# A change to a kernel

A Trainium2 kernel in Tile. Each change is traced through the code before it is run; then its result is given, and at the end why.

## The inputs

From the reference program:

~~~python
D_MODEL = 1024
BATCH = 1
SEQ = 2048
DEPTH = 1
DEC_BATCH = 8
DEC_SEQ = 1
PAST_LEN = 16384
PAGE_SIZE = 128
EPS = 1e-6
D_LRU = D_MODEL
LRU_BLOCKS = 8
LRU_BW = D_LRU // LRU_BLOCKS
LRU_C = 8.0
CONV_W = 4
GLA_HEADS = 4
GLA_DV = D_MODEL // GLA_HEADS
GLA_DK = GLA_DV // 2
GLA_RANK = 16
GLA_TAU = 16.0
GLA_CHUNK = 64
D_GLA = GLA_HEADS * GLA_DV
D_MIX = D_LRU + D_GLA
IN_SIZES = (D_LRU, D_LRU, GLA_HEADS * GLA_DK, GLA_HEADS * GLA_DK, D_GLA, GLA_RANK, D_GLA)
D_IN = sum(IN_SIZES)
SPLITS = [int(s) for s in np.cumsum(IN_SIZES)[:-1]]
kernel_name = "hymba_rglru_gla_adaln_step"
_drawn_inputs = setup_inputs
def setup_inputs(seed: int = 0) -> dict:
    key = jax.random.key(seed)
    ks = jax.random.split(key, 24)
    nrm = lambda k, s, sc: jax.random.normal(k, s, jnp.float32) * sc
    u = jax.random.uniform(ks[14], (DEPTH, D_LRU), jnp.float32, 0.9, 0.999)
    s = u ** (1.0 / LRU_C)
    lru_lambda = jnp.log(s) - jnp.log1p(-s)
    return {
        "x_prompt": nrm(ks[0], (BATCH, SEQ, D_MODEL), 1.0),
        "x_sample": nrm(ks[1], (DEC_BATCH, DEC_SEQ, D_MODEL), 1.0),
        "state_lru_h": nrm(ks[2], (DEPTH, DEC_BATCH, D_LRU), 0.5),
        "state_lru_conv": nrm(ks[3], (DEPTH, DEC_BATCH, CONV_W - 1, D_LRU), 1.0),
        "state_gla": nrm(ks[4], (DEPTH, DEC_BATCH, GLA_HEADS, GLA_DK, GLA_DV), 1.0),
        "c_prompt": nrm(ks[5], (BATCH, D_MODEL), 1.0),
        "c_sample": nrm(ks[6], (DEC_BATCH, D_MODEL), 1.0),
        "g_norm": 1.0 + nrm(ks[7], (DEPTH, D_MODEL), 0.02),
        "w_ada": nrm(ks[8], (DEPTH, D_MODEL, 3 * D_MODEL), 0.5 * D_MODEL ** -0.5),
        "b_ada": nrm(ks[9], (DEPTH, 3 * D_MODEL), 0.02),
        "w_in": nrm(ks[10], (DEPTH, D_MODEL, D_IN), D_MODEL ** -0.5),
        "conv_w": nrm(ks[11], (DEPTH, CONV_W, D_LRU), CONV_W ** -0.5),
        "conv_b": nrm(ks[12], (DEPTH, D_LRU), 0.02),
        "w_gate_x": nrm(ks[13], (DEPTH, LRU_BLOCKS, LRU_BW, LRU_BW), LRU_BW ** -0.5),
        "b_gate_x": nrm(ks[15], (DEPTH, D_LRU), 0.02),
        "w_gate_a": nrm(ks[16], (DEPTH, LRU_BLOCKS, LRU_BW, LRU_BW), LRU_BW ** -0.5),
        "b_gate_a": nrm(ks[17], (DEPTH, D_LRU), 0.02),
        "lru_lambda": lru_lambda,
        "w_gla_g2": nrm(ks[18], (DEPTH, GLA_RANK, GLA_HEADS * GLA_DK), GLA_RANK ** -0.5),
        "b_gla_g2": nrm(ks[19], (DEPTH, GLA_HEADS * GLA_DK), 0.02),
        "g_gla_norm": 1.0 + nrm(ks[20], (DEPTH, GLA_HEADS, GLA_DV), 0.02),
        "w_out": nrm(ks[21], (DEPTH, D_MIX, D_MODEL), D_MIX ** -0.5),
        "g_final": 1.0 + nrm(ks[22], (D_MODEL,), 0.02),
    }
def setup_inputs(seed=0):
    import zlib
    import numpy as np
    out = dict(_drawn_inputs(seed))
    spreads = {}
    factors = {'b_gate_x': 8.0, 'b_gate_a': 8.0, 'b_gla_g2': 5.926, 'g_gla_norm': 8.0, 'g_final': 2.796}
    for name, (base, spread) in spreads.items():
        noise = np.random.default_rng([zlib.crc32(name.encode()), seed]).standard_normal(out[name].shape)
        drawn = base * np.exp(spread * noise) if base else spread * noise
        out[name] = __import__('jax').numpy.asarray(drawn.astype(out[name].dtype))
    for name, factor in factors.items():
        out[name] = (out[name] * factor).astype(out[name].dtype)
    return out
~~~

## The kernel

This version passes the check below. Parts that the changes do not touch are left out, as marked.

~~~python
import heapq
from contextlib import ExitStack, contextmanager
import concourse.bass as bass
import concourse.tile as tile
from concourse import mybir
from concourse._compat import with_exitstack
F32 = mybir.dt.float32
F32R = mybir.dt.float32r
I32 = mybir.dt.int32
AF = mybir.ActivationFunctionType
OP = mybir.AluOpType
P = 128
D = 1024
KT = D // P
T = 2048
TH = T // 2
NS = 8
H = 4
DK = 128
DV = 256
RANK = 16
EPS = 1e-6
# ... lines 23 to 25 left out
NROW = 46
KM = 16
PAD, PAD_XP, PAD_WO = 16, 32, 32
SEGS = (((0, 512), (512, 512)), ((0, 384), (384, 384), (768, 264)))
HEADS = (3, 0, 1, 2)
LRU_TILES = ((0,), (1, 2), (3, 4), (5, 6, 7))
def dram(ap, off, pattern):
    return bass.AP(tensor=ap.tensor, offset=ap.offset + off, ap=pattern)
@with_exitstack
def hybrid_kernel(ctx, tc, i, o):
    nc = tc.nc
    V, S, G, PE, SP = nc.vector, nc.scalar, nc.gpsimd, nc.tensor, nc.sync
    const = ctx.enter_context(tc.tile_pool(name="const", bufs=1))
    dpool = ctx.enter_context(tc.tile_pool(name="dpool", bufs=1, space=bass.MemoryType.DRAM))
    psum = ctx.enter_context(tc.tile_pool(name="psum", bufs=1, space=bass.MemoryType.PSUM))
    def acc():
        return psum.tile([P, 512], F32, tag="acc", name="acc", bufs=4)
    def tps():
        return psum.tile([P, 512], F32, tag="tp", name="tp", bufs=2)
    mixd = dpool.tile([16, P, 16, P], F32, tag="mixd", name="mixd")
    gated = dpool.tile([P, 256], F32, tag="gated", name="gated")
    vsd = dpool.tile([H, NS, DV], F32, tag="vsd", name="vsd")
    ident = const.tile([P, P], F32, name="ident")
    p1 = ExitStack()
    cp = p1.enter_context(tc.tile_pool(name="cp", bufs=1))
    hnp = p1.enter_context(tc.tile_pool(name="hnp", bufs=1))
    wp = p1.enter_context(tc.tile_pool(name="wp", bufs=2))
    xp = p1.enter_context(tc.tile_pool(name="xp", bufs=2))
    xp.tile([P, PAD_XP], F32, name="pad", bufs=1)
    jp = xp.tile([P, 512], I32, tag="f512", name="jp")[:, :P]
    G.iota(jp, pattern=[[1, P]], base=0, channel_multiplier=-1)
    V.tensor_scalar(ident, jp, 0.0, None, op0=OP.is_equal)
    stT = const.tile([P, KT, 20], F32, name="stT")
    mixs = const.tile([P, 16, NS], F32, name="mixs")
    sel4 = const.tile([P, NS], F32, name="sel4")
    sel2 = const.tile([P, 2, NS], F32, name="sel2")
# ... lines 62 to 64 left out
    mask = cp.tile([P, 1, P], F32, name="mask")
    V.tensor_scalar(mask[:, 0], jp, 0.0, None, op0=OP.is_ge)
    jc = cp.tile([P, 1], I32, name="jc")
    V.tensor_copy(jc, jp[:, 0:1])
    am = cp.tile([P, 4, P], F32, name="am")
    V.memset(am, 0.0)
    amh = cp.tile([P, 4, P], F32R, name="amh")
    aml = cp.tile([P, 4, P], F32R, name="aml")
    vecT = cp.tile([P, KT, NROW], F32, name="vecT")
    sc = cp.tile([P, KT, 32], F32, tag="sc", name="sc")
    V.memset(sc, 0.0)
    Gm = cp.tile([P, KT, 9], F32, name="Gm")
    Sh = cp.tile([P, KT, 9], F32, name="Sh")
    gsc = cp.tile([P, KT], F32, name="gsc")
    hbx = cp.tile([P, KT], F32, name="hbx")
    hba = cp.tile([P, KT], F32, name="hba")
    lc2 = cp.tile([P, KT], F32, name="lc2")
    lc4 = cp.tile([P, KT], F32, name="lc4")
    St = [cp.tile([P, DV], F32, name=f"S{h}") for h in range(H)]
    xac = cp.tile([P, KT, 3], F32, name="xac")
    hc = cp.tile([P, KT], F32, name="hc")
    g2s = cp.tile([P, H * DK], F32R, name="g2s")
# ... lines 87 to 89 left out
    def in_order():
        traced = nc.cur_bb.bb.instructions
        before = {id(x) for x in traced}
        yield
        for x in list(traced):
            if id(x) in before or x.engine == SP.engine:
                continue
            if x.engine in last:
                tc.add_manual_dep(x, last[x.engine].name, mybir.DependencyInfo(
                    mybir.DependencyClass.NoSync, mybir.DependencyReason.DATA), reason="in_order")
            last[x.engine] = x
    def rsqrt(pool, out, ss, n, rows, scale):
        y = pool.tile([P, 16], F32, tag="rs_y", name="rs_y", bufs=1)[:rows, :n]
        t = pool.tile([P, 16], F32, tag="rs_t", name="rs_t", bufs=1)[:rows, :n]
        x = pool.tile([P, 16], F32, tag="rs_x", name="rs_x", bufs=1)[:rows, :n]
        V.tensor_scalar(x, ss, scale, EPS, op0=OP.mult, op1=OP.add)
        V.tensor_scalar(t.bitcast(I32), x.bitcast(I32), 1, None, op0=OP.logical_shift_right)
        V.tensor_scalar(y.bitcast(I32), t.bitcast(I32), -1, 0x5F3759DF, op0=OP.mult, op1=OP.add)
        for it in range(3):
            V.tensor_tensor(t, y, y, op=OP.mult)
            V.scalar_tensor_tensor(t, t, -0.5, x, op0=OP.mult, op1=OP.mult)
            V.scalar_tensor_tensor(out if it == 2 else y, t, 1.5, y, op0=OP.add, op1=OP.mult)
    gls = hnp.tile([P, TH + NS], F32R, name="gls")
    for c in (0, 512, TH + NS - 512):
        S.copy(gls[:, c:c + 512], am)
    hnp.tile([P, PAD], F32, name="pad")
    hh = hnp.tile([P, KT, TH + 64], F32R, name="hh")
    hl = hnp.tile([P, KT, TH + 64], F32R, name="hl")
    def square_sum(pool, out, x, m, n, tag="f512"):
        junk = pool.tile([P, 1024], mybir.dt.bfloat16, tag=tag, name="junk", bufs=2)
        S.activation(junk[:m, :n], x, AF.Square, accum_out=out)
    def squares(pool, xt, m=P, tag="f512", ss=None, j0=0):
        if ss is None:
            ss = pool.tile([P, 4], F32, tag="ss", name="ss", bufs=2)
        for j, x in enumerate(xt, j0):
            square_sum(pool, ss[:m, j:j + 1], x[:m], m, D, tag)
        return ss
    def scales(pool, ss, n, m=P):
        rs = pool.tile([P, 4], F32, tag="rs", name="rs", bufs=2)
        rsqrt(pool, rs[:m, :n], ss[:m, :n], n, m, 1.0 / D)
        return rs
    def times(xt, rs, m=P, j0=0):
        for j, x in enumerate(xt, j0):
            V.tensor_scalar(x[:m], x[:m], rs[:m, j:j + 1], None, op0=OP.mult)
    def normalize(pool, xt, m=P, tag="f512"):
        times(xt, scales(pool, squares(pool, xt, m, tag), len(xt), m), m)
    def modulate(xt, g, kts):
        c = slice(g * 256, (g + 1) * 256)
        for k2 in range(kts[0], kts[1], 2):
            pt = tps().rearrange("p (k t) -> p k t", k=2)
            f = xp.tile([P, 2, 256], F32, tag="f512", name="hnf")
# ... lines 141 to 148 left out
    def turn(xt, k):
        pt = tps()
        for m, kt in enumerate(k):
            for j, x in enumerate(xt):
                PE.transpose(pt[:, (m * len(xt) + j) * P:(m * len(xt) + j + 1) * P], x[:, kt * P:(kt + 1) * P], ident)
        return pt
    def apply(pt, t0, k, m):
        c = slice(t0 * P, (t0 + m) * P)
        f = xp.tile([P, 512], F32, tag="f512", name="hnf")
        w = m * P
        for j, kt in enumerate(k):
            S.activation(f[:, j * w:(j + 1) * w], pt[:, j * w:(j + 1) * w], AF.Identity,
                         scale=Gm[:, kt, 8:9], bias=Sh[:, kt, 8:9])
        h, l = [y[:, k[0]:k[-1] + 1, c] for y in (hh, hl)]
        f = f.rearrange("p (k t) -> p k t", t=w)
        G.tensor_scalar(h, f, 1.0, 0.0, op0=OP.mult, op1=OP.add)
        V.tensor_tensor(l, f, h.bitcast(F32), op=OP.subtract)
    def hn_load(g):
        xt = []
        for j in range(2):
            q = 2 * g + j
            if q in (0, 1, 7):
                x = xp.tile([P, TH + NS], F32, tag="xt", name="xt")[:, :D]
            elif q == 2:
                x = gp.tile([P, D], F32, tag="on", name="xo")
            else:
                x = gp.tile([P, D], F32, tag="vh" if q < 5 else "vl", name="xv", bufs=2)
            t0 = TH + q * P
            SP.dma_start(x, i["x_prompt"][0, t0:t0 + P])
            xt.append(x)
        normalize(xp, xt)
        return xt
    fs = cp.tile([P, KT, NS], F32, name="fs")
    def modulate_samples(pool, xn):
        pt = tps()[:, :64].rearrange("p (k b) -> p k b", b=NS)
        for kt in range(KT):
            PE.transpose(pt[:, kt], xn[:NS, kt * P:(kt + 1) * P], ident[:NS, :NS])
        V.tensor_tensor(fs, pt, Gm[:, :, :NS], op=OP.mult)
        V.tensor_tensor(fs, fs, Sh[:, :, :NS], op=OP.add)
    def hn_sample():
        c = slice(TH, TH + NS)
        V.tensor_copy(hh[:, :, c], fs)
        V.tensor_tensor(hl[:, :, c], fs, hh[:, :, c].bitcast(F32), op=OP.subtract)
    parts = {}
    stores, splits = [], []
    def weights(col, n, k0=0, nk=KT, samples=False, both=None, later=False):
        q = 48 if n == DV else 0
        c = slice(q, q + nk * n)
        if both is None:
            both = wp.tile([P, 2, 1088], F32R, tag="w", name="w", bufs=3)
        hi, lo = [both[:, j, c].rearrange("p (k n) -> p k n", n=n) for j in range(2)]
        known = (col, k0) in parts
        raw = None
        if samples or not known:
            raw = wp.tile([P, 1088], F32, tag="wr", name="wr")[:, :nk * n].rearrange("p (k n) -> p k n", n=n)
            SP.dma_start(raw, i["w_in"][0, k0 * P:(k0 + nk) * P, col:col + n].rearrange("(k p) n -> p k n", p=P))
        split = [lambda: S.copy(hi, raw),
                 lambda: V.tensor_tensor(lo, raw, hi.bitcast(F32), op=OP.subtract)]
        if known:
            SP.dma_start(both[:, :, c].bitcast(F32), parts[col, k0])
        else:
            splits.extend(split)
            if not later:
                split_parts()
            parts[col, k0] = dpool.tile([P, 2, nk * n], F32, tag=f"w{col}_{k0}", name="parts")
            stores.append((parts[col, k0], both[:, :, c].bitcast(F32)))
            if not later:
                store_parts()
        return hi, lo, raw
    def split_parts(n=2):
        for _ in range(n):
            splits.pop(0)()
    def store_parts():
        while stores:
            SP.dma_start(*stores.pop(0))
    def value_weights(h, samples):
        n = DV + (RANK if h == HEADS[0] else 0)
        return [weights(V0 + h * DV, n, k0, 4, samples) for k0 in (0, 4)]
    drips = []
    def drip():
        if drips:
            drips.pop(0)()
    def value_mm(ps, c, w, n, kts):
        for kt in range(*kts):
            hi, lo, _ = w[kt // 4]
            PE.matmul(ps, hh[:, kt, c], hi[:, kt % 4], start=kt == 0, stop=False)
            PE.matmul(ps, hh[:, kt, c], lo[:, kt % 4], start=False, stop=False)
            PE.matmul(ps, hl[:, kt, c], hi[:, kt % 4], start=False, stop=kt == KT - 1)
            if kt % 2:
                drip()
    begun = {}
    def begin_values(tts, kts):
        for tt in tts:
            if tt not in begun:
                begun[tt] = acc()
            value_mm(begun[tt][:, :DV + RANK], slice(tt * P, (tt + 1) * P), wv0, DV + RANK, kts)
    stx = ExitStack()
    st = stx.enter_context(tc.tile_pool(name="start", bufs=1))
    def x_pair(n):
        x = st.tile([P, 2, D], F32, tag=f"x{n % 2}", name="x")
        return [x[:, 0], x[:, 1]]
    xt0 = x_pair(0) + x_pair(1)
    def load_x(t):
        SP.dma_start(xt0[t], i["x_prompt"][0, t * P:(t + 1) * P])
    crow = st.tile([P, D], F32, tag="crow", name="crow")[:9]
    rows = st.tile([NROW, D], F32, tag="rows", name="rows")
    g2r = st.tile([48, 512], F32, name="g2r")
    bsc = st.tile([P, KT], F32, name="bsc")
    def load_rows(q, rws):
        for r, n, w, src in rws:
            q.dma_start(rows[r:r + n, :w], src)
    def vectors(a, b):
        pv = tps().rearrange("p (k r) -> p k r", r=64)
        for kt in range(KT):
            PE.transpose(pv[:, kt, :b], rows[:b, kt * P:(kt + 1) * P], ident[:b, :b])
        V.tensor_copy(vecT[:, :, a:b], pv[:, :, a:b])
    def constants():
# ... lines 266 to 268 left out
        la = st.tile([P, KT], F32, name="la")
        lb = st.tile([P, KT], F32, name="lb")
# ... lines 271 to 274 left out
        V.tensor_tensor(la, lb, la, op=OP.subtract)
        V.tensor_scalar(lc2, la, 4.0, None, op0=OP.mult)
        V.tensor_scalar(lc4, la, -2.0, None, op0=OP.mult)
    def rank_weights():
        g2h = st.tile([48, 512], F32R, name="g2h")
        ml = st.tile([P, 2], F32, name="ml")
        V.tensor_scalar(ml[:, 0:1], jc, -float(RANK), None, op0=OP.is_le)
        V.tensor_scalar(ml[:, 1:2], jc, -2.0 * RANK, None, op0=OP.is_gt)
        V.tensor_tensor(ml[:, 0:1], ml[:, 0:1], ml[:, 1:2], op=OP.mult)
        V.tensor_scalar(ml[:, 1:2], ml[:, 0:1], -1.0, 1.0, op0=OP.mult, op1=OP.add)
        V.tensor_copy(g2h, g2r)
        V.tensor_tensor(g2r, g2r, g2h.bitcast(F32), op=OP.subtract)
        V.tensor_scalar(g2r, g2r, ml[:48, 0:1], None, op0=OP.mult)
        V.scalar_tensor_tensor(g2s[:48], g2h.bitcast(F32), ml[:48, 1:2], g2r, op0=OP.mult, op1=OP.add)
    with tc.tile_pool(name="ada", bufs=1, side="right") as ap:
        wa = []
        def load_ada(c, kts=(0, 4)):
            for kt in kts:
                for n in range(2):
                    w = ap.tile([P, 4, 256], F32, tag="wada", name="wada", bufs=8)
                    SP.dma_start(w, dram(i["w_ada"], kt * P * 3 * D + n * D + c * 256,
                                         [[3 * D, P], [P * 3 * D, 4], [1, 256]]))
                    wa.append(w)
# ... lines 298 to 321 left out
        pa = psum.tile([P, 4, P], F32, tag="kv", name="pa", bufs=1)
        def ada(c, kts):
            for kt in range(*kts):
                for q in range(2):
                    for n in range(2):
                        g = 2 * q + n
                        PE.matmul(pa[32 * g:32 * g + 32, c], sc[:, kt],
                                  wa[4 * c + kt // 4 * 2 + n][:, kt % 4, q * P:(q + 1) * P],
                                  start=kt == 0, stop=kt == KT - 1)
        def ada_end(c):
            ar = st.tile([P, P], F32, tag="ar", name="ar", bufs=2)
            V.tensor_copy(ar, pa[:, c])
            pt = psum.tile([P, 512], F32, tag="o", name="pt", bufs=1)[:, :P]
            PE.transpose(pt, ar, ident)
            pt = pt.rearrange("p (k n r) -> p k n r", k=2, n=2)
            k = slice(2 * c, 2 * c + 2)
            V.tensor_tensor(Sh[:, k], pt[:, :, 0, :9], vecT[:, k, R_BADA:R_BADA + 1].to_broadcast([P, 2, 9]), op=OP.add)
            V.tensor_tensor(Gm[:, k], pt[:, :, 1, :9], bsc[:, k, None].to_broadcast([P, 2, 9]), op=OP.add)
            V.tensor_tensor(Gm[:, k], Gm[:, k], vecT[:, k, R_GN:R_GN + 1].to_broadcast([P, 2, 9]), op=OP.mult)
# ... lines 341 to 377 left out
    xt0 = [None] * 4 + [xp.tile([P, TH + NS], F32, tag="xt", name="xt")[:, :D] for t in range(2)] + x_pair(1)
# ... lines 379 to 382 left out
    wkq0.append(weights(Q0 + HEADS[0] * DK, DK, both=st.tile([P, 2, D], F32R, tag="x0", name="wq"), later=True))
    xsr = st.tile([P, D], F32, tag="crow", name="xsr")
# ... lines 385 to 389 left out
        def evict(tt, ps):
            hi, lo = vh[tt // 4][:, tt % 4], vl[tt // 4][:, tt % 4]
            S.copy(hi, ps[:, :DV])
            V.tensor_tensor(lo, ps[:, :DV], hi.bitcast(F32), op=OP.subtract)
            return low_rank(ps[:, DV:n], slice(0, P), tt * P, st)
        def second(g, u):
            x = xt0[4 + 2 * g:6 + 2 * g]
            apply(turn(x, (2 * u, 2 * u + 1)), 4 + 2 * g, (2 * u, 2 * u + 1), 2)
        def pair(a, kts):
            for kt in range(*kts):
                for tt in (a, a + 1):
                    if tt not in begun:
                        begun[tt] = acc()
                    value_mm(begun[tt][:, :n], slice(tt * P, (tt + 1) * P), wv0, n, (kt, kt + 1))
# ... lines 404 to 412 left out
            def middle():
                rs = scales(st, ss, 2)
                for f in ranks:
                    f()
                times(xt0[4:6], rs)
                split_parts()
# ... lines 419 to 440 left out
        def rest():
            for f in ranks:
                f()
        return v, prep, rest
    gpx = ExitStack()
    gp = gpx.enter_context(tc.tile_pool(name="gp", bufs=1, side="right", reuse_waits="tile"))
    lp = None
    def open_lp():
        nonlocal lp
        stx.close()
        lp = p1.enter_context(tc.tile_pool(name="lp", bufs=1, reuse_waits="tile"))
    def project(w, c0, n, mid=None):
        hi, lo, _ = w
        ps = acc()
# ... lines 455 to 464 left out
    def spill(y, ct, half, c0, n):
        npr = min(n, TH - c0)
        t0 = (half * TH + c0) // P
        (G if half == 1 and ct in LRU_TILES[3][1:] else S).dma_start(
            mixd[t0:t0 + npr // P, :, ct].rearrange("t p c -> p t c"),
            y[:, :npr].rearrange("p (t c) -> p t c", c=P))
        if npr < n:
            V.tensor_copy(mixs[:, ct, :NS], y[:, npr:n])
    pend = []
    clock = [0, 0]
    def after(units, fn, gla=False):
        clock[1] += 1
        heapq.heappush(pend, (clock[0] + units, clock[1], fn, gla))
    def tick(units=1.0):
        clock[0] += units
        while pend and pend[0][0] <= clock[0]:
            heapq.heappop(pend)[2]()
    def flush():
        while pend:
            heapq.heappop(pend)[2]()
    def flush_gla():
        while any(e[3] for e in pend):
            e = min(e for e in pend if e[3])
            pend.remove(e)
            heapq.heapify(pend)
            e[2]()
    def ada_gate():
        pg = acc()
        def step(kt):
            ws = [xp.tile([P, TH + NS], F32, tag="xt", name="xt")[:, :D] for _ in range(2)]
            for n, w in enumerate(ws):
                SP.dma_start(w, i["w_ada"][0, (kt + n) * P:(kt + n + 1) * P, 2 * D:])
            def mm():
                for n in (1, 0):
                    for g in range(4):
                        PE.matmul(pg[32 * g:32 * g + 32, :256], sc[:, kt + n], ws[n][:, g * 256:(g + 1) * 256],
                                  start=kt == 0 and n == 1, stop=kt == KT - 2 and n == 0)
                if kt + 2 < KT:
                    step(kt + 2)
                else:
                    gr = xp.tile([P, 512], F32, tag="f512", name="gr")[:, :256]
                    S.copy(gr, pg[:, :256])
                    SP.dma_start(gated, gr)
            after(3, mm)
        step(0)
    def low_rank(src, r, t0, pool=None):
        m = r.stop - r.start
        g48 = (pool or gp).tile([P, 48], F32R, tag="g48", name="g48", bufs=4 if pool else 2)
# ... lines 513 to 516 left out
        def turn48():
            if q == 0:
                pt48[0] = tps()
            PE.transpose(pt48[0][:48, q * P:q * P + m], g48[r].bitcast(F32), ident[r, r])
            if q == 3 or t0 == TH:
                V.tensor_copy(gls[:48, t0 - q * P:t0 + m], pt48[0][:48, :q * P + m])
        return turn48
    pt48 = [None]
    def sample_values(h, w, n):
        n4 = n // 4
        vs = gp.tile([P, DV], F32, tag="os", name="vs")
        ps = acc()
# ... lines 529 to 543 left out
    def new_values():
        return [[gp.tile([P, 4, DV], F32R, tag=tag, name=tag, bufs=2) for _ in range(2)] for tag in ("vh", "vl")]
# ... lines 546 to 550 left out
        for tt in range(8):
# ... lines 552 to 567 left out
    def decay(h, c0, n):
        ps = acc()
        PE.matmul(ps[:, :n], g2s[:, h * DK:(h + 1) * DK], gls[:, c0:c0 + n], start=True, stop=True)
        ps = ps[:, :n]
        b2 = vecT[:, h, R_BG2:R_BG2 + 1]
        xb = gp.tile([P, 512], F32, tag="xb", name="xb", bufs=3)[:, :n]
        e = gp.tile([P, 512], F32, tag="e", name="e", bufs=2)[:, :n]
        S.activation(e, ps, AF.Abs, bias=b2)
        V.tensor_scalar(xb, ps, b2, 0.0, op0=OP.add, op1=OP.min)
        S.activation(e, e, AF.Exp, scale=-1.0)
        S.activation(e, e, AF.Ln, bias=1.0)
        V.tensor_tensor(xb, xb, e, op=OP.subtract)
        return xb
    def gla_decay(half, h, s, begin=None, b=None):
# ... lines 582 to 589 left out
        if npr < n:
            smp = gp.tile([P, 3, NS], F32, tag="smp", name="smp")
# ... lines 592 to 595 left out
        f = gp.tile([P, 8], F32, tag="f", name="f", bufs=3)
# ... lines 597 to 600 left out
        mid = gp.tile([P, 4], F32, tag="mid", name="mid")
# ... lines 602 to 604 left out
        e2 = gp.tile([P, 512], F32, tag="e", name="e", bufs=2)
# ... lines 606 to 624 left out
    def gla_start(half, h, s, prep):
        qi, ki, f, _ = prep
# ... lines 627 to 641 left out
        kT = [xp.tile([P, 512], F32R, tag="f512", name="kTh"), gp.tile([P, 512], F32R, tag="kTl", name="kTl")]
        S.copy(kT[0][:, :nch * P], pk[:, :nch * P])
        V.tensor_tensor(kT[1][:, :nch * P], pk[:, :nch * P], kT[0][:, :nch * P].bitcast(F32), op=OP.subtract)
        on = gp.tile([P, 4, DV], F32, tag="on", name="on")
        ss = gp.tile([P, 4], F32, tag="oss", name="oss")
# ... lines 647 to 649 left out
    def gla_chunk(half, h, s, c, prep, run, v):
        qi, _, f, _ = prep
        kT, on, ss = run
        first = half == 0 and s == 0 and c == 0
        t = slice(c * P, (c + 1) * P)
        pkv = psum.tile([P, 512], F32, tag="kv", name="pkv", bufs=1)[:, :DV]
        tt = SEGS[half][s][0] // P + c
# ... lines 657 to 660 left out
        po = psum.tile([P, 512], F32, tag="o", name="po", bufs=1)[:, :DV]
# ... lines 662 to 672 left out
    def gla_norm(nch, run):
        _, on, ss = run
        rs = gp.tile([P, 4], F32, tag="ors", name="ors")
        rsqrt(gp, rs[:, :nch], ss[:, :nch], nch, P, 1.0 / DV)
        for c in range(nch):
            V.tensor_scalar(on[:, c], on[:, c], rs[:, c:c + 1], None, op0=OP.mult)
    def sample_state(h, smp, b0, st, done):
        if b0 == 0:
            st[:] = [cp.tile([P, NS, 32], F32, tag="sc", name="qm"), gp.tile([P, DV], F32, tag="os", name="os")]
            V.memset(st[0], 0.0)
        qm = st[0]
        vb = xp.tile([P, 4, DV], F32, tag="xt", name="xt")
        SP.dma_start(vb, dram(vsd, (h * NS + b0) * DV, [[0, P], [DV, 4], [1, DV]]))
        s0 = xp.tile([P, 4, DV], F32, tag="xt", name="xt")
# ... lines 687 to 694 left out
    def sample_out(h, b0, st, s0, done):
        qm, os_ = st
        po = psum.tile([P, 512], F32, tag="o", name="po", bufs=1)[:, :DV]
# ... lines 698 to 703 left out
        V.tensor_tensor(os_, os_, po, op=OP.add)
        ss = gp.tile([P, 4], F32, tag="oss2", name="oss2")
        rs = gp.tile([P, 4], F32, tag="ors2", name="ors2")
# ... lines 707 to 710 left out
    def silu2(w, c0, n):
        ps = project(w, c0, n)
        z = lp.tile([P, 512], F32, tag="zs", name="zs", bufs=4)[:, :n]
        S.activation(z, ps, AF.Tanh, scale=0.5)
        V.scalar_tensor_tensor(z, z, 1.0, ps, op0=OP.add, op1=OP.mult)
        return z
# ... lines 717 to 755 left out
        def finish(s):
            if (s, 1) not in zs or (s == 2 and os_[0] is None):
                after(1, lambda: finish(s), True)
                return
            gla_out(half, h, s, prep[s, "run"][1], os_[0] if s == 2 else None, [zs[s, 0], zs[s, 1]])
        def sample(smp, b0):
            sample_state(h, smp, b0, state, lambda: os_.__setitem__(0, state[1]))
# ... lines 763 to 789 left out
    def lru_units(half, last_a=None):
# ... lines 791 to 794 left out
        def t_(tag, dt=F32, extra=0):
            return lp.tile([P, TH + NS + extra], dt, tag=tag, name=tag)
# ... lines 797 to 819 left out
        def gates(t, ss):
# ... lines 821 to 824 left out
            for s in ss:
                c0, sn = SEGS[half][s]
                c = slice(c0, c0 + sn)
                for g, (out, bias) in enumerate(((tx, hbx), (tg, hba))):
                    ps = acc()[:, :sn]
                    PE.matmul(ps, wgh[:, g], xh[:, c], start=True, stop=False)
                    PE.matmul(ps, wgh[:, g], xl[:, c], start=False, stop=False)
                    PE.matmul(ps, wgl[:, g], xh[:, c], start=False, stop=True)
                    S.activation(out[:, c], ps, AF.Tanh, bias=bias[:, j:j + 1], scale=0.5)
            if ss[-1] < len(SEGS[half]) - 1:
                return
            a = last_a() if last_a else t_("xl")
# ... lines 837 to 847 left out
            else:
# ... lines 849 to 851 left out
                V.tensor_copy(stT[:, j, 12:20], h[:, sm])
            res.append(h)
        def out(j, s, h, z):
            if not h:
                after(1, lambda: out(j, s, h, z))
                return
            c0, sn = SEGS[half][s]
            V.scalar_tensor_tensor(z, h[0][:, c0:c0 + sn], 0.5, z, op0=OP.mult, op1=OP.mult)
            spill(z, j, half, c0, sn)
        class Tile:
            pass
        def xa_load(j):
# ... lines 864 to 866 left out
            wg = lp.tile([P, 2, 2, P], F32R, tag="wg", name="wg", bufs=2)
# ... lines 868 to 871 left out
            raw = lp.tile([P, 2, P], F32, tag="wgr", name="wgr")
            SP.dma_start(raw[:, 0], i["w_gate_x"][0, j])
            SP.dma_start(raw[:, 1], i["w_gate_a"][0, j])
            S.copy(t.wgh, raw)
            V.tensor_tensor(t.wgl, raw, t.wgh.bitcast(F32), op=OP.subtract)
            parts[j] = dpool.tile([P, 2, 2, P], F32, tag=f"wg{j}", name="parts")
            SP.dma_start(parts[j], wg.bitcast(F32))
            return t
        def xa_unit(t, s):
# ... lines 881 to 892 left out
            if last_a is None:
                after(3 if j == LRU_TILES[3][-1] else 2, lambda: gates(t, [s]))
            elif s == len(SEGS[half]) - 1:
                after(3 if j == LRU_TILES[3][-1] else 2, lambda: gates(t, range(s + 1)))
        def za_load(t):
            t.wz = weights(ZA + t.j * P, P)
        def za_unit(t, s):
            c0, sn = SEGS[half][s]
            z = silu2(t.wz, c0, sn)
            after(2, lambda: out(t.j, s, t.res, z))
            tick()
        return xa_load, xa_unit, za_load, za_unit
    def lru(half, js):
        xa_load, xa_unit, za_load, za_unit = lru_units(half)
        ss = range(len(SEGS[half]))
        for j in js:
            t = xa_load(j)
            for s in ss:
                xa_unit(t, s)
            za_load(t)
            for s in ss:
                za_unit(t, s)
    def lru_last_a(js):
# ... lines 916 to 922 left out
        for s in range(2):
            xa_unit(t, s)
            za_unit(t, s)
            for g in range(2 * s, 2 * s + 2):
                for k in range(0, KT, 2):
                    drips.append(lambda g=g, k=k: modulate(xt[g], g, (k, k + 2)))
                if g == 0:
                    drips.append(lambda: xt.append(hn_load(3)))
        drips.append(hn_sample)
    for k, h in enumerate(HEADS):
        gla_head(0, h, wv0 if k == 0 else None)
        if k == 0:
            ada_gate()
        if k < 3:
            lru(0, LRU_TILES[k])
        else:
            lru_last_a(LRU_TILES[k])
    for k, h in enumerate(HEADS):
        gla_head(1, h)
        lru(1, LRU_TILES[k][:1] if k == 3 else LRU_TILES[k])
    flush_gla()
    gpx.close()
    mp = ctx.enter_context(tc.tile_pool(name="mp", bufs=1, side="right", reuse_waits="tile"))
    mixes = {}
    order = [k for k in range(KM) if k not in LRU_TILES[3][1:]] + list(LRU_TILES[3][1:])
    place = {k: q for q, k in enumerate(order)}
    runs = [[], []]
    for q, k in enumerate(order):
        r = runs[q // 8]
        if r and r[-1][-1][1] == k - 1:
            r[-1].append((q, k))
        else:
            r.append([(q, k)])
    woh, wol = {}, {}
    woh[order[0]] = mp.tile([P, D], F32R, name="woh_first")
    wol[order[0]] = mp.tile([P, D], F32R, name="wol_first")
    def load_mix(tt, pool, raw, pieces=((0, 8), (8, KM))):
        mh = pool.tile([P, KM, P], F32R, tag="mh", name="mh", bufs=1)
        ml = pool.tile([P, KM, P], F32R, tag="ml", name="ml", bufs=1)
        mr = []
        for q in (0, 8):
            mr.append(raw())
            for p in runs[q // 8]:
                n = len(p)
                SP.dma_start(mr[-1][:, p[0][0] - q:p[0][0] - q + n], mixd[tt, :, p[0][1]:p[0][1] + n])
        for a, b in pieces:
            r = mr[a // 8][:, a % 8:b - a // 8 * 8]
            S.copy(mh[:, a:b], r)
            V.tensor_tensor(ml[:, a:b], r, mh[:, a:b].bitcast(F32), op=OP.subtract)
        mixes[tt] = mh, ml
    def mix_raw():
        return mp.tile([P, D], F32, tag="raw", name="mr", bufs=2).rearrange("p (k t) -> p k t", t=P)
    raws = {}
    pss = tps()
    def load_wo(k, pool=mp, tag="raw", bufs=2):
        raws[k] = pool.tile([P, D], F32, tag=tag, name="raw", bufs=bufs)
        SP.dma_start(raws[k], i["w_out"][0, k * P:(k + 1) * P])
    def split_wo(q):
        k = order[q]
        S.copy(woh[k], raws[k])
        V.tensor_tensor(wol[k], raws[k], woh[k].bitcast(F32), op=OP.subtract)
    def sample_mm(q):
        for g in (2, 3, 0, 1) if q % 2 else ():
            k = order[q - 1 + g // 2]
            n = g % 2
            PE.matmul(pss[32 * g:32 * g + NS], mixs[:, k], raws[k][:, n * 512:(n + 1) * 512],
                      start=q < 2, stop=q >= KM - 2)
    load_mix(0, mp, mix_raw)
    load_wo(order[0])
    split_wo(0)
    sample_mm(0)
    for q in (1, 2):
        load_wo(order[q])
        sample_mm(q)
    xa_load, xa_unit, za_load, za_unit = lru_units(
        1, lambda: xp.tile([P, TH + NS], F32, tag="xt", name="xt"))
    ts = []
    for j in LRU_TILES[3][1:]:
        ts.append(xa_load(j))
        for q in range(3):
            xa_unit(ts[-1], q)
# ... lines 1004 to 1009 left out
    wo = ctx.enter_context(tc.tile_pool(name="wo", bufs=1, reuse_waits="tile"))
    def wo_tiles(ks):
        for k in ks:
            woh[k] = wo.tile([P, D], F32R, name=f"woh{k}")
            wol[k] = wo.tile([P, D], F32R, name=f"wol{k}")
    wo.tile([P, PAD_WO], F32, name="pad")
    wo_tiles(order[-2:])
    gbc = wo.tile([P, D], F32, name="gbc")
    gfin = wo.tile([P, D], F32, name="gfin")
    ev = wo.tile([P, 512], F32, name="ev")
    V.memset(ev, 0.0)
    sr = wo.tile([P, D], F32, tag="x", name="x", bufs=3)[:20]
    bgt = wo.tile([P, D], F32, tag="x", name="x", bufs=3)
    gs = wo.tile([P, D], F32, tag="x", name="x", bufs=3)
    for tag, dt, n in (("mr", F32, D), ("mh", F32R, 2 * D), ("ml", F32R, 2 * D)):
        wo.tile([P, n], dt, tag=tag, name="place", bufs=1)
    wo_tiles(order[1:-2])
    def gate_bias():
        SP.dma_start(gfin, dram(i["g_final"], 0, [[0, P], [1, D]]))
        SP.dma_start(gbc.rearrange("p (g n) -> p g n", g=4), dram(gated, 8 * 256, [[0, P], [32 * 256, 4], [1, 256]]))
        SP.dma_start(gs[:NS].rearrange("p (g n) -> p g n", g=4), dram(gated, 0, [[256, NS], [32 * 256, 4], [1, 256]]))
        SP.dma_start(bgt, dram(i["b_ada"], 2 * D, [[0, P], [1, D]]))
        V.tensor_tensor(gbc, gbc, bgt, op=OP.add)
        V.tensor_tensor(gs[:NS], gs[:NS], bgt[:NS], op=OP.add)
    def mix_raw1():
        return wo.tile([P, D], F32, tag="mr", name="mr", bufs=1).rearrange("p (k t) -> p k t", t=P)
    def mm3(ps, tt, k, c, first, last):
        mh, ml = mixes[tt]
        q = place[k]
        PE.matmul(ps, mh[:, q], woh[k][:, c], start=first, stop=False)
        PE.matmul(ps, mh[:, q], wol[k][:, c], start=False, stop=False)
        PE.matmul(ps, ml[:, q], woh[k][:, c], start=False, stop=last)
    halves = (slice(0, 512), slice(512, D))
    lasts = (slice(0, 512), slice(512, 768), slice(768, D))
    class Out:
        def __init__(self, tt, m=P):
            self.m = m
            self.x = wo.tile([P, D], F32, tag="x", name="x", bufs=3)[:m]
            self.r = [wo.tile([P, 512], F32, tag="f512", name="r", bufs=2)[:m] for _ in range(2)]
            self.ss = wo.tile([P, 4], F32, tag="ss", name="ss")[:m]
            self.n = 0
            src = i["x_prompt"][0, tt * P:(tt + 1) * P] if tt < 16 else i["x_sample"].rearrange("b s d -> (b s) d")
            self.dst = o[0][0, tt * P:(tt + 1) * P] if tt < 16 else o[1].rearrange("b s d -> (b s) d")
            SP.dma_start(self.x, src)
        def piece(self, c, ps, g):
            m = self.m
            x, r = self.x[:, c], self.r[c.start // 512][:, c.start % 512:(c.stop - 1) % 512 + 1]
            V.tensor_tensor(r, ps, g[:m, c], op=OP.mult)
            V.tensor_tensor(x, r, x, op=OP.add)
            junk = wo.tile([P, 512], mybir.dt.bfloat16, tag="junk", name="junk")
            S.activation(junk[:m, :c.stop - c.start], x, AF.Square, accum_out=self.ss[:, self.n:self.n + 1])
            V.tensor_tensor(r, x, gfin[:m, c], op=OP.mult)
            if c.stop < D:
                b, q = self.ss[:, 3:4], self.ss[:, self.n:self.n + 1]
                if self.n:
                    V.scalar_tensor_tensor(b, q, 1.0 / D, b, op0=OP.mult, op1=OP.add)
                else:
                    V.tensor_scalar(b, q, 1.0 / D, EPS, op0=OP.mult, op1=OP.add)
            self.n += 1
        def finish(self):
            m, b, ss = self.m, self.ss[:, 3:4], self.ss[:, self.n - 1:self.n]
            v = wo.tile([P, 1], F32, tag="v", name="v")[:m]
            y = wo.tile([P, 1], F32, tag="y", name="y")[:m]
            t = wo.tile([P, 1], F32, tag="t", name="t")[:m]
# ... lines 1074 to 1080 left out
            V.tensor_scalar(self.r[1], self.r[1], y, None, op0=OP.mult)
            for c, r in zip(halves, self.r):
                SP.dma_start(self.dst[:, c], r)
    def state_outputs():
        for n in range(2):
            pt = tps()
            for k in range(4):
                PE.transpose(pt[:20, k * P:(k + 1) * P], stT[:, n * 4 + k], ident)
            S.copy(sr[:, n * 512:(n + 1) * 512], pt[:20])
        SP.dma_start(o[3][0, 0], sr[0:3])
        SP.dma_start(o[2][0], sr[3:4])
        SP.dma_start(o[6][0, :, 2], sr[4:12])
        SP.dma_start(o[5][0], sr[12:20])
        SP.dma_start(o[6][0, :, 0:2], i["state_lru_conv"][0, :, 1:3])
    ps = {(tt, n): acc() for tt in range(2) for n in range(2)}
    done = [0, 0]
    for q, k in enumerate(order):
        if q > 2:
            load_wo(k, *((wo, "mr", 1) if q % 3 == 2 else ()))
            sample_mm(q)
        if q:
            split_wo(q)
        if q == 8:
            state_outputs()
        if q == 1:
            load_mix(1, wo, mix_raw1)
        for tt, z1 in ((0, q + 1), (1, q + 1 - 2)):
            for z in range(done[tt], z1 if tt in mixes else 0):
                for n in range(2):
                    mm3(ps[tt, n], tt, order[z], halves[n], z == 0, z == KM - 1)
                done[tt] = z + 1
    gate_bias()
    for z in range(done[1], KM):
        for n in range(2):
            mm3(ps[1, n], 1, order[z], halves[n], z == 0, z == KM - 1)
    load_mix(2, mp, mix_raw, ((0, 8), (8, KM)))
    x = Out(0)
    for n in range(2):
        x.piece(halves[n], ps[0, n], gbc)
    x.finish()
    for g in range(4):
        r = slice(32 * g, 32 * g + NS)
        (S.copy if g % 2 else V.tensor_copy)(ev[r], pss[r])
    x = Out(16, NS)
    for n in range(2):
        pt = tps()
        PE.matmul(pt[:NS], sel2[:, n], ev, start=True, stop=True)
        x.piece(halves[n], pt[:NS], gs)
    x.finish()
    x = Out(1)
    for n in range(2):
        x.piece(halves[n], ps[1, n], gbc)
    x.finish()
    load_mix(3, wo, mix_raw)
    for tt in range(2, 16):
        x = Out(tt)
        for c in lasts if tt == 15 else halves:
            pt = acc()[:, :c.stop - c.start]
            for q, k in enumerate(order):
                mm3(pt, tt, k, c, q == 0, q == KM - 1)
            x.piece(c, pt, gbc)
        x.finish()
        if tt + 2 < 16:
            load_mix(tt + 2, wo if tt % 2 else mp, mix_raw)
_INS = ["x_prompt", "x_sample", "state_lru_h", "state_lru_conv", "state_gla", "c_prompt", "c_sample",
        "g_norm", "w_ada", "b_ada", "w_in", "conv_w", "conv_b", "w_gate_x", "b_gate_x", "w_gate_a",
        "b_gate_a", "lru_lambda", "w_gla_g2", "b_gla_g2", "g_gla_norm", "w_out", "g_final"]
_OUTS = [(1, 2048, 1024), (8, 1, 1024), (1, 1, 1024), (1, 1, 3, 1024), (1, 1, 4, 128, 256),
         (1, 8, 1024), (1, 8, 3, 1024), (1, 8, 4, 128, 256)]
def build(shapes):
    import concourse.bacc as bacc
    nc = bacc.Bacc("TRN2", target_bir_lowering=False, num_devices=1)
    ins = {n: nc.dram_tensor(f"in_{n}_dram", shapes[n], F32, kind="ExternalInput").ap() for n in _INS}
    outs = [nc.dram_tensor(f"out_{k}_dram", s, F32, kind="ExternalOutput").ap() for k, s in enumerate(_OUTS)]
    with tile.TileContext(nc) as tc:
        hybrid_kernel(tc, ins, outs)
    return nc
def kernel(**inputs):
    import numpy as np
    from concourse.bass_utils import run_bass_kernel_spmd
    arrays = {f"in_{n}_dram": np.ascontiguousarray(inputs[n]) for n in _INS}
    nc = build({n: inputs[n].shape for n in _INS})
    r = run_bass_kernel_spmd(nc, [arrays], core_ids=[0])
    return tuple(r.results[0][f"out_{k}_dram"] for k in range(len(_OUTS)))
~~~

## The check

Each version is built for the chip and then run in the instruction-level simulator with its race detector on. The run must end, and the outputs must be finite and agree with the reference within bounds. A version can fail by a data race, a semaphore race, a deadlock, NaN or inf, wrong values, a read of memory that it has not written, or a refusal by the build. The simulator fills memory that was never written with NaN and refuses most reads of bytes that still belong to an earlier tile. Tile gives a tile its slot at its first write; tiles of one tag take their slots in the order in which the code first writes them, while other ready work may be reordered; a deadlock over slots is found when the kernel is built.

## Change 1, to the kernel above

~~~diff
--- before.py
+++ after.py
@@ -954,9 +954,10 @@
         else:
             r.append([(q, k)])
     woh, wol = {}, {}
-    woh[order[0]] = mp.tile([P, D], F32R, name="woh_first")
-    wol[order[0]] = mp.tile([P, D], F32R, name="wol_first")
-    def load_mix(tt, pool, raw, pieces=((0, 8), (8, KM))):
+    for k in order[:2]:
+        woh[k] = mp.tile([P, D], F32R, name=f"woh{k}")
+        wol[k] = mp.tile([P, D], F32R, name=f"wol{k}")
+    def load_mix(tt, pool, raw, pieces=((0, 8), (8, KM - 2), (KM - 2, KM))):
         mh = pool.tile([P, KM, P], F32R, tag="mh", name="mh", bufs=1)
         ml = pool.tile([P, KM, P], F32R, tag="ml", name="ml", bufs=1)
         mr = []
@@ -964,17 +965,17 @@
             mr.append(raw())
             for p in runs[q // 8]:
                 n = len(p)
-                SP.dma_start(mr[-1][:, p[0][0] - q:p[0][0] - q + n], mixd[tt, :, p[0][1]:p[0][1] + n])
+                (G if tt < 2 and p[0][1] in LRU_TILES[3][1:] else SP).dma_start(mr[-1][:, p[0][0] - q:p[0][0] - q + n], mixd[tt, :, p[0][1]:p[0][1] + n])
         for a, b in pieces:
             r = mr[a // 8][:, a % 8:b - a // 8 * 8]
             S.copy(mh[:, a:b], r)
             V.tensor_tensor(ml[:, a:b], r, mh[:, a:b].bitcast(F32), op=OP.subtract)
         mixes[tt] = mh, ml
     def mix_raw():
-        return mp.tile([P, D], F32, tag="raw", name="mr", bufs=2).rearrange("p (k t) -> p k t", t=P)
+        return mp.tile([P, D], F32, tag="raw", name="mr", bufs=4).rearrange("p (k t) -> p k t", t=P)
     raws = {}
     pss = tps()
-    def load_wo(k, pool=mp, tag="raw", bufs=2):
+    def load_wo(k, pool=mp, tag="raw", bufs=4):
         raws[k] = pool.tile([P, D], F32, tag=tag, name="raw", bufs=bufs)
         SP.dma_start(raws[k], i["w_out"][0, k * P:(k + 1) * P])
     def split_wo(q):
@@ -987,13 +988,15 @@
             n = g % 2
             PE.matmul(pss[32 * g:32 * g + NS], mixs[:, k], raws[k][:, n * 512:(n + 1) * 512],
                       start=q < 2, stop=q >= KM - 2)
+    load_wo(order[0])
+    load_wo(order[1])
     load_mix(0, mp, mix_raw)
-    load_wo(order[0])
     split_wo(0)
-    sample_mm(0)
-    for q in (1, 2):
-        load_wo(order[q])
-        sample_mm(q)
+    split_wo(1)
+    def second_rows():
+        sample_mm(1)
+        load_wo(order[2])
+    after(4, second_rows)
     xa_load, xa_unit, za_load, za_unit = lru_units(
         1, lambda: xp.tile([P, TH + NS], F32, tag="xt", name="xt"))
     ts = []
@@ -1008,22 +1011,39 @@
     flush()
     p1.close()
     wo = ctx.enter_context(tc.tile_pool(name="wo", bufs=1, reuse_waits="tile"))
-    def wo_tiles(ks):
-        for k in ks:
+    def wo_tiles(*qs):
+        for k in [order[q] for q in qs]:
             woh[k] = wo.tile([P, D], F32R, name=f"woh{k}")
             wol[k] = wo.tile([P, D], F32R, name=f"wol{k}")
+    def places(tag, n, bufs=1, dt=F32):
+        for _ in range(bufs):
+            wo.tile([P, n], dt, tag=tag, name="place", bufs=bufs)
+    def gap(n):
+        wo.tile([P, n], F32, tag=f"gap{len(gaps)}", name="gap")
+        gaps.append(n)
+    gaps = []
     wo.tile([P, PAD_WO], F32, name="pad")
-    wo_tiles(order[-2:])
-    gbc = wo.tile([P, D], F32, name="gbc")
+    places("mr", D, 3)
+    places("mh", 2 * D, 1, F32R)
     gfin = wo.tile([P, D], F32, name="gfin")
-    ev = wo.tile([P, 512], F32, name="ev")
-    V.memset(ev, 0.0)
     sr = wo.tile([P, D], F32, tag="x", name="x", bufs=3)[:20]
     bgt = wo.tile([P, D], F32, tag="x", name="x", bufs=3)
     gs = wo.tile([P, D], F32, tag="x", name="x", bufs=3)
-    for tag, dt, n in (("mr", F32, D), ("mh", F32R, 2 * D), ("ml", F32R, 2 * D)):
-        wo.tile([P, n], dt, tag=tag, name="place", bufs=1)
-    wo_tiles(order[1:-2])
+    wo_tiles(10, 11, 12, 13, 14, 15, 8)
+    places("f512", 512, 2)
+    gap(192)
+    wo_tiles(2)
+    gap(128)
+    wo_tiles(3)
+    gap(128)
+    places("ml", 2 * D, 1, F32R)
+    gap(64)
+    wo_tiles(4, 9)
+    gbc = wo.tile([P, D], F32, name="gbc")
+    gap(192)
+    wo_tiles(5, 6, 7)
+    ev = wo.tile([P, 512], F32, name="ev")
+    V.memset(ev, 0.0)
     def gate_bias():
         SP.dma_start(gfin, dram(i["g_final"], 0, [[0, P], [1, D]]))
         SP.dma_start(gbc.rearrange("p (g n) -> p g n", g=4), dram(gated, 8 * 256, [[0, P], [32 * 256, 4], [1, 256]]))
@@ -1032,7 +1052,7 @@
         V.tensor_tensor(gbc, gbc, bgt, op=OP.add)
         V.tensor_tensor(gs[:NS], gs[:NS], bgt[:NS], op=OP.add)
     def mix_raw1():
-        return wo.tile([P, D], F32, tag="mr", name="mr", bufs=1).rearrange("p (k t) -> p k t", t=P)
+        return wo.tile([P, D], F32, tag="mr", name="mr", bufs=3).rearrange("p (k t) -> p k t", t=P)
     def mm3(ps, tt, k, c, first, last):
         mh, ml = mixes[tt]
         q = place[k]
@@ -1093,27 +1113,31 @@
         SP.dma_start(o[5][0], sr[12:20])
         SP.dma_start(o[6][0, :, 0:2], i["state_lru_conv"][0, :, 1:3])
     ps = {(tt, n): acc() for tt in range(2) for n in range(2)}
-    done = [0, 0]
-    for q, k in enumerate(order):
-        if q > 2:
-            load_wo(k, *((wo, "mr", 1) if q % 3 == 2 else ()))
-            sample_mm(q)
-        if q:
+    def step(tt, z):
+        for n in range(2):
+            mm3(ps[tt, n], tt, order[z], halves[n], z == 0, z == KM - 1)
+    rows = {q: (wo, "mr", 3) if q % 2 else () for q in range(3, KM)}
+    lag, nrow = 5, 3
+    with in_order():
+        step(0, 0)
+        step(0, 1)
+        for q in range(2, KM):
+            for n in range(nrow, min(q + 6, KM)):
+                load_wo(order[n], *rows[n])
+            nrow = q + 6
             split_wo(q)
-        if q == 8:
-            state_outputs()
-        if q == 1:
-            load_mix(1, wo, mix_raw1)
-        for tt, z1 in ((0, q + 1), (1, q + 1 - 2)):
-            for z in range(done[tt], z1 if tt in mixes else 0):
-                for n in range(2):
-                    mm3(ps[tt, n], tt, order[z], halves[n], z == 0, z == KM - 1)
-                done[tt] = z + 1
+            if q == 4:
+                load_mix(1, wo, mix_raw1)
+            if q >= lag:
+                step(1, q - lag)
+            step(0, q)
+            if q % 2:
+                sample_mm(q)
+        for q in range(KM - lag, KM):
+            step(1, q)
+        state_outputs()
     gate_bias()
-    for z in range(done[1], KM):
-        for n in range(2):
-            mm3(ps[1, n], 1, order[z], halves[n], z == 0, z == KM - 1)
-    load_mix(2, mp, mix_raw, ((0, 8), (8, KM)))
+    load_mix(2, mp, mix_raw)
     x = Out(0)
     for n in range(2):
         x.piece(halves[n], ps[0, n], gbc)
@@ -1149,7 +1173,7 @@
          (1, 8, 1024), (1, 8, 3, 1024), (1, 8, 4, 128, 256)]
 def build(shapes):
     import concourse.bacc as bacc
-    nc = bacc.Bacc("TRN2", target_bir_lowering=False, num_devices=1)
+    nc = bacc.Bacc("TRN2", target_bir_lowering=False, num_devices=1, dynamic_dma_scratch_size=2048)
     ins = {n: nc.dram_tensor(f"in_{n}_dram", shapes[n], F32, kind="ExternalInput").ap() for n in _INS}
     outs = [nc.dram_tensor(f"out_{k}_dram", s, F32, kind="ExternalOutput").ap() for k, s in enumerate(_OUTS)]
     with tile.TileContext(nc) as tc:
~~~

### Trace

**Step 1. The hunks in order.**
- `woh`/`wol` in `mp` now cover `order[:2]`. The default `pieces` become (0,8), (8,14), (14,16).
- `load_mix` issues some DMAs from `G` when `tt < 2`.
- Tag `raw` in `mp` goes from 2 to 4 slots.
- Prologue: rows 0 and 1 load before mix 0 and both are split. `sample_mm(1)` and `load_wo(order[2])` go into `after(4, second_rows)`.
- Pool `wo` gets a new layout through `places` and `gap`. Tag `mr` goes from 1 to 3 slots, and `mix_raw1` follows.
- Main loop: prefetch through `q + 6`, `load_mix(1)` at q = 4, lag 5, `state_outputs` last, everything inside `in_order()`.
- The third mix load uses the default pieces.
- `build` sets `dynamic_dma_scratch_size=2048`.

**Step 2. Order and pieces.** `LRU_TILES[3][1:]` is (6, 7). So `order` is 0..5, 8..15, 6, 7, and positions 14 and 15 hold k = 6 and 7. With piece (8,14), `a % 8` = 0 and `b - 8` = 6, giving columns 0:6. With (14,16) it is 6:8. Each raw half holds 8 blocks, so the indices fit. In `runs[1]` the run (6, 7) is its own DMA because 13→6 is not consecutive (position 14 follows k = 15). `G` issues it with F32 on both sides, which is a plain copy and legal. The tiles 6 and 7 of half 1 are spilled into `mixd[8..15]`, while `tt < 2` reads rows 0 and 1 from half 0, so that source was written earlier.

**Step 3. Tag `raw` in the prologue.** First writes run rows 0, 1, mix half A, mix half B, filling four slots. `split_wo(0)`, `split_wo(1)` and the copies of mix 0 read them. Row 2 takes the next free slot, wanted by `load_wo(order[2])`. Row 0 is read by `split_wo(0)` and by `sample_mm(1)`, where g = 2, 3 use `order[1]` and g = 0, 1 use `order[0]`. Both are traced before row 2's load. `flush()` runs `second_rows` before the main loop if no tick did, so `raws[order[2]]` exists at q = 2. Nothing circular here.

**Step 4. `sample_mm` flags.** For q = 1, `start=q < 2` is true for both k of each n. The issue order is g = 2, 3 (order[1]), then 0, 1 (order[0]). The second matmul of each n again has start set. Does that lose the product of `order[1]`? In the earlier code the same function ran at q = 1 with the same expression. g = 2 writes partitions 64..71, g = 3 writes 96..103, g = 0 writes 0..7 and g = 1 writes 32..39. These are four separate quadrants, each started once, and the diff leaves them unchanged. `sel2` sums them later. No product is lost.

**Step 5. Prefetch trips.** `rows[q]` is `(wo, "mr", 3)` for odd q and empty for even q; `nrow` starts at 3.
- q = 2: `range(3, 8)` loads rows 3, 4, 5, 6, 7. Rows 3, 5, 7 take all three `mr` slots. Rows 4 and 6 take `raw`.
- q = 3: `range(8, 9)` loads row 8 into `raw`. Then come `split_wo(3)`, `step(0, 3)` and `sample_mm(3)`, which are the last readers of rows 2 and 3.
- q = 4: `range(9, 10)` loads row 9 into `mr`, in the slot that row 3 left. Then `split_wo(4)`.

For `raw`: rows 2, 4, 6, 8 fill four slots. Row 10 loads at q = 5, after row 2's last reader `sample_mm(3)`. That tag keeps moving.

**Step 6. Where does `load_mix(1)` get its raw tiles?** Still at q = 4, `load_mix(1, wo, mix_raw1)` calls `mix_raw1()` twice. It returns `wo.tile([P, D], F32, tag="mr", name="mr", bufs=3)`, the same pool and tag as the odd rows. The three slots are then held by rows 5, 7 and 9. The `places("mr", D, 3)` tiles are never written and hold nothing. Readers of the occupants:
- row 5: `split_wo(5)` at q = 5 and `sample_mm(5)`
- row 7: `split_wo(7)` at q = 7 and `sample_mm(7)`
- row 9: `split_wo(9)` at q = 9 and `sample_mm(9)`

So the first DMA of the mix half cannot start until row 5 is released by readers traced later.

**Step 7. Can the scheduler run those readers first?** Without constraints, `split_wo(5)` needs nothing from mix 1 and could be moved ahead. The loop, however, sits in `with in_order():`. That walks `traced`, skips what was traced before the block and what is on `SP.engine`, and for each other instruction calls `tc.add_manual_dep(x, last[x.engine].name, ...)`. Every ScalarE instruction in the block therefore follows the previous one in written order, and the same holds for VectorE and TensorE.

ScalarE's chain is: copy of `split_wo(4)`, three copies `S.copy(mh[:, a:b], r)` of `load_mix(1)`, then the copy of `split_wo(5)`. The cycle is:
- `S.copy(woh[order[5]], raws[order[5]])` follows `S.copy(mh[:, 0:8], r)` by the chain
- that copy reads `mr[0]`, so it follows its DMA
- the DMA needs an `mr` slot, so it follows the release of row 5, 7 or 9
- every one of those releases follows a `split_wo` on ScalarE that lies after the mix copy.

VectorE closes the same loop through the `wol` subtraction. TensorE closes another: `step(1, 0)` at q = 5 precedes `sample_mm(5)` and reads mix 1.

**Step 8. Recheck of the count.** Could row 9 not yet be allocated, leaving row 3's slot for the mix? It is loaded at the top of q = 4, before `load_mix(1)`, and tiles of one tag are first written in code order. Even if one slot were free, the second half would still need another, with rows 5 and 7 holding the rest. The deadlock does not depend on one off-by-one slot.

**Step 9. Remaining places.** `ev` and its `memset` keep a write before the copies from `pss`. `wo_tiles` covers positions 10–15, 8, 2, 3, 4, 9, 5, 6, 7, and `mp` holds 0 and 1, so all 16 exist. The accumulators `ps` take four `acc` slots and none is requested inside the loop; `state_outputs` uses `tps`, where `pss` holds one of two slots. The space sum cannot be formed, since the pools `const` and `lp` are partly unseen. The Trainium skill, in its page on DMA, places descriptor rings in an SBUF carveout, but what a 2048 setting does to it is not stated. `chunks`, `lru_units` and the lines declaring `last` are left out and do not affect the cycle.

**Step 10. Weighing.** The `mr` cycle arises from printed lines alone and holds on every schedule, because the chain forbids the reordering that would break it. Slots are assigned while building, so this should surface there as a deadlock before any simulated value matters. An out-of-space refusal is only an unformed possibility. The forecast is a deadlock over tag `mr`.

Verdict before the run: it deadlocks (chance of passing: 6 in 100).

### Result

The version deadlocked.

~~~text
DeadlockException: Deadlock detected!
Tile mr_11685 (needed by I-11686, InstDMACopy from kernel.py::968) is waiting for a slot of tag 'mr' (without tag= or offset=, a tile's tag is its name) of pool 'wo' (bufs=3); all of that tag's slots are held by raw_11651, raw_11655, raw_11679.
Tile raw_11739 (needed by I-11740, InstDMACopy from kernel.py::980) is waiting for a slot of tag 'raw' (without tag= or offset=, a tile's tag is its name) of pool 'mp' (bufs=4); all of that tag's slots are held by raw_11649, raw_11653, raw_11665, raw_11703.
If the tiles on a line above must be live at the same time, raise bufs= for their tag or give some of them another tag.
  line 1186, in kernel: nc = build({n: inputs[n].shape for n in _INS})
  line 1179, in build: with tile.TileContext(nc) as tc:
~~~

## Trying a fix

Steps 6 and 7 found it: `mr_11685` (line 968) is mix 1's first raw half; `raw_11651`, `raw_11655`, `raw_11679` are rows 5, 7, 9. `raw_11739` (line 980), an even row, queues behind. Mix 1 needs two slots outside `mr`; tag `x` stays idle until `state_outputs`.

~~~diff
--- before.py
+++ after.py
@@ -1053,5 +1053,5 @@
         V.tensor_tensor(gs[:NS], gs[:NS], bgt[:NS], op=OP.add)
     def mix_raw1():
-        return wo.tile([P, D], F32, tag="mr", name="mr", bufs=3).rearrange("p (k t) -> p k t", t=P)
+        return wo.tile([P, D], F32, tag="x", name="mr", bufs=3).rearrange("p (k t) -> p k t", t=P)
     def mm3(ps, tt, k, c, first, last):
         mh, ml = mixes[tt]
~~~

Mix 1 takes two of the three `x` slots, and its own copies release them before `sr`, `gs` and `bgt` need theirs. Odd rows alone then use `mr`: row 11 follows `sample_mm(5)`, row 13 `sample_mm(7)`; even rows rotate likewise through `raw`. No space is added. What remains is a fault hidden behind the deadlock: the smaller DMA scratch, the new layout, or a race. These weigh less than the closed cycle. Chance of passing: 85 in 100.

The patched version passed the check.

The run confirms that moving mix 1's raw halves to `x` cures the deadlock; it was not made on a chip. Prefetch, lag and forced order stay. The new tag does not hold back `gs` and `bgt`: both are first written after `sr`, whose first write follows mix 1's copies in the forced order. "Mix 1 needs two slots outside `mr`" is false: by the printed order one free `mr` slot would do, as would requesting the halves before the rows. No second place needs mending.

## Why change 1 failed

The deciding rule is in the check's text: a tile takes its slot at its first write, and tiles of one tag are first written in code order. The added edges of `in_order()` then fix which reader can release a slot. In the first kernel this loop was not in `in_order()`, and `load_mix(1, wo, mix_raw1)` ran at q = 1, before any row used that tag.

On a chip. The build stops while the instructions are being ordered, so no program exists and nothing reaches a chip.

The trace in hindsight. Steps 6 and 7 decided it: the count of the occupants, then the ScalarE chain that puts the mix copies before `split_wo(5)`.

Step 1 is false in "prefetch through `q + 6`": the end of the range is excluded, so the last row loaded is `q + 5`. Step 9 is false in listing `lru_units` as left out: it is printed in part. Step 2 is false in "13→6 is not consecutive": the k before 6 is 15. Step 5 is false in counting `step(0, 3)` among "the last readers of rows 2 and 3": `mm3` reads `woh` and `wol`, not `raws`. None of these touches the cycle. Step 5 is also false in "That tag keeps moving": the message shows `raw` full, since row 4's last reader `sample_mm(5)` follows `step(1, 0)` in the TensorE chain.

Step 8 is false in "the second half would still need another" and in "does not depend on one off-by-one slot": with one free `mr` slot, the first mix half would release it after its copy and subtraction for piece (0, 8). Both precede the second half's copies, so the second half could reuse the slot. The first kernel puts both halves through one `mr` slot. Row 9 taking row 3's slot is therefore part of the fault.

The result settles that the deadlock is met while building. Step 9 left the space sum and the 2048 setting open; the patched version keeps that layout and that setting and passes, so neither fails this check.

To carry over. When a loop is put under forced per-engine order, list a tag's occupants at each new request and check that for at least one occupant no releasing reader is ordered, by an engine's chain or by its data, after an instruction that needs the new tile.
